# A change to a kernel

A Trainium2 kernel in raw Bass. Each change is traced through the code before it is run; then its result is given, and at the end why.

## The inputs

From the reference program:

~~~python
D_MODEL = 1024
BATCH = 1
SEQ = 256
DEPTH = 2
CTX_LEN = 256
GRID_W = 64
W_FOURIER = D_MODEL // 2
N_FOURIER_GROUPS = 4
W_SSM = D_MODEL // 2
SSM_GROUP = 16
N_SSM_GROUPS = W_SSM // SSM_GROUP
SSM_STATE = 64
DT_MIN = 1e-3
DT_MAX = 1e-1
D_FF = ((8 * D_MODEL // 3 + 255) // 256) * 256
N_EXPERTS = 8
TOP_K = 2
D_FF_EXPERT = 7 * D_MODEL // 2
N_DENSE = (DEPTH + 1) // 2
N_MOE = DEPTH // 2
OFF_SSM = W_FOURIER
OFF_GA = W_FOURIER + W_SSM
OFF_GB = OFF_GA + D_MODEL
IN_COLS = OFF_GB + D_MODEL
EPS = 1e-6
POS_BASE = 10000.0
kernel_name = 'fourier_s5_gated_moe_diffusion_block'
~~~

The reference program's inputs, by name, type and shape:

~~~text
x: float32 [1, 256, 1024]
c: float32 [1, 1024]
ctx: float32 [1, 256, 1024]
c_ctx: float32 [1024]
w_mod: float32 [2, 1024, 6144]
b_mod: float32 [2, 6144]
norm1_g: float32 [2, 1024]
norm2_g: float32 [2, 1024]
w_in: float32 [2, 1024, 3072]
w_four: float32 [2, 512, 1024]
ssm_a_re: float32 [2, 2, 32, 64]
ssm_a_im: float32 [2, 2, 32, 64]
ssm_log_dt: float32 [2, 2, 32]
ssm_b_re: float32 [2, 2, 32, 64, 16]
ssm_b_im: float32 [2, 2, 32, 64, 16]
ssm_c_re: float32 [2, 2, 32, 16, 64]
ssm_c_im: float32 [2, 2, 32, 16, 64]
ssm_d: float32 [2, 512]
w_glu_a: float32 [2, 512, 1024]
w_glu_b: float32 [2, 512, 1024]
w_out: float32 [2, 1024, 1024]
ffn_w_gate: float32 [1, 1024, 2816]
ffn_w_up: float32 [1, 1024, 2816]
ffn_w_down: float32 [1, 2816, 1024]
moe_w_router: float32 [1, 1024, 8]
moe_b_router: float32 [1, 8]
moe_w_gate: float32 [1, 8, 1024, 3584]
moe_w_up: float32 [1, 8, 1024, 3584]
moe_w_down: float32 [1, 8, 3584, 1024]
final_g: float32 [1024]
~~~

## The kernel

This version passes the check below. Parts that the changes do not touch are left out, as marked.

~~~python
from contextlib import ExitStack
import numpy as np
import concourse.bass as bass
from concourse import mybir
F32 = mybir.dt.float32
F32R = mybir.dt.float32r
I32 = mybir.dt.int32
U32 = mybir.dt.uint32
ALU = mybir.AluOpType
ACT = mybir.ActivationFunctionType
AX = mybir.AxisListType
P = 128
# ... lines 13 to 19 left out
MB = WF // P
CHUNK = 8
NCH = NT // CHUNK
ST = 64
SG = 16
# ... lines 25 to 31 left out
RING = 3
MRING = 3
SLOT = 4096
NLAG = 2 * CHUNK - 1
GW = NLAG * SG
# ... lines 37 to 39 left out
ITS = 2 * MB
# ... lines 41 to 72 left out
def program(nc, a, out, bps, cks, gds, uds, yds):
    top = ExitStack()
    with top:
        def sem(name):
            return top.enter_context(nc.semaphore(name))
        def sb(stack, name, shape, dt=F32):
            return stack.enter_context(nc.sbuf_tensor(name, shape, dt))
# ... lines 80 to 97 left out
        cond_in = sem("cond_in")
        inputs_in = sem("inputs_in")
        table_in = sem("table_in")
        raw_in = sem("raw_in")
        params_in = sem("params_in")
# ... lines 103 to 108 stand in the diff
        mod_rows_taken = sem("mod_rows_taken")
        mod_cols_done = sem("mod_cols_done")
        mod_cols_taken = sem("mod_cols_taken")
        bbar_ready = sem("bbar_ready")
        powers_made = sem("powers_made")
        bw_stored = sem("bw_stored")
        c_made = sem("c_made")
        b_masked = sem("b_masked")
        cw_stored = [sem(f"cw_stored{i}") for i in range(2)]
        lags_done = sem("lags_done")
        g_made = sem("g_made")
        g_stored = sem("g_stored")
        u_stored = sem("u_stored")
        pack_in = sem("pack_in")
        toep_in = sem("toep_in")
        y_stored = [sem(f"y_stored{i}") for i in range(2)]
# ... lines 125 to 130 left out
        w_high = sem("w_high")
# ... lines 132 to 139 left out
        mix_ready = sem("mix_ready")
# ... lines 141 to 185 left out
        def place(key):
            b, n = bank_of[key]
            if key in dense_at:
                return ps[:, b, :], dense_done, bank_free[b], dense_at[key], n
            if key in lag_at:
                return ps[:, b, :], lags_done, bank_free[b], lag_at[key], n
            return ps[:, b, :], side_done, bank_free[b], side_at[key], n
        def bank_for(pe, key):
            bank, _, free, _, n = place(key)
# ... lines 195 to 197 left out
        def arrived(eng, key):
            bank, done, free, i, _ = place(key)
            eng.wait_ge(done, i + 1)
            return bank, free
        def taken(eng, key):
            _, _, free, _, n = place(key)
# ... lines 204 to 268 left out
        zt = sb(mix, "zt", [P, CHUNK, 2, 32])
        lam1 = sb(mix, "lam1", [P, 2, 2 * 32])
        wv = sb(mix, "wv", [P, 2, 2 * 32])
        raw = sb(mix, "raw", [P, 2, 2, 32, SG])
        tmp = sb(mix, "tmp", [P, 32 * SG])
        work1 = ExitStack()
        CW1 = sb(work1, "CW1", [P, 2, 4, (CHUNK + 1) * SG])
        LB1 = sb(work1, "LB1", [P, 4, 2, 32])
        Gs1 = sb(work1, "Gs1", [P, 2, GW])
        work1.close()
        BP0 = sb(mix, "BP0", [P, 2, 4, P])
        BWs = sb(mix, "BWs", [P, 4, 2, P])
        G = sb(mix, "G", [P, KD, NT])
        pack = sb(mix, "pack", [P, MB, NT])
        GR = sb(mix, "GR", [P, 2 * SLOT])
        G2 = GR[:, 0:SLOT].rearrange("p (k t) -> p k t", k=KD)
        R3 = GR[:, SLOT:2 * SLOT]
        Q = R3.rearrange("p (a m c) -> p a m c", a=4, m=4)
# ... lines 287 to 294 left out
        BP1 = sb(prep, "BP1", [P, 2, 4, P])
# ... lines 296 to 298 left out
        CW0 = sb(work, "CW0", [P, 2, 4, (CHUNK + 1) * SG])
        LB0 = sb(work, "LB0", [P, 4, 2, 32])
        Gs0 = sb(work, "Gs0", [P, 2, GW])
        work.close()
        stage = sb(mix, "stage", [P, MB, NT])
# ... lines 304 to 310 stand in the diff
        hid = sb(ffn_whole, "hid", [P, max(PARTS), NT])
        ffn_whole.close()
        ffn = ExitStack()
        hidl = sb(ffn, "hidl", [P, max(PARTS), NT], F32R)
        hidh = sb(ffn, "hidh", [P, max(PARTS), NT], F32R)
# ... lines 316 to 340 left out
        S = sb(moe, "S", [P, 2, P])
# ... lines 342 to 371 left out
        block = top.enter_context(nc.Block())
# ... lines 373 to 388 left out
        def _(sp):
            sp.dma_start(silu_c[:], a["cT"]).then_inc(cond_in, 16)
            sp.dma_start(con[:, :], a["con"]).then_inc(inputs_in, 16)
            def ring_load(key):
# ... lines 393 to 396 left out
                if key[0] == "bp":
                    sp.wait_ge(bw_stored, 16 * 4 * (key[2] + 1))
                if key[0] == "ck":
                    for b in range(2):
                        sp.wait_ge(cw_stored[b], 16 * (4 * key[1] + 2 * (key[2] + 1)))
                if n >= RING:
# ... lines 403 to 405 left out
                    else:
                        _, done, _, at, _ = place(last_use[before])
                        sp.wait_ge(done, at + 1)
                src = tile_src(key)
                sp.dma_start(ring[n % RING][:, 0:src.shape[-1]], src).then_inc(landed[n % RING], 16)
            def pack_load(l):
                sp.wait_ge(u_stored, 16 * 4 * (l + 1))
# ... lines 413 to 416 left out
            def toep_load(l):
                sp.wait_ge(g_stored, 16 * 2 * (l + 1))
                for m in range(4):
                    _, done, _, at, _ = place(("dft2", l, m, 1))
                    sp.wait_ge(done, at + 1)
# ... lines 422 to 425 left out
            def ys_move(l, mh):
# ... lines 427 to 431 left out
                for j in range(CHUNK):
                    sp.dma_start(dv.rearrange("m (g p) (j c) -> j p (m g) c", p=SG, j=CHUNK)[j],
                                 yv[SG * j:SG * j + SG]).then_inc(y_stored[mh], 16)
                sp.wait_ge(y_stored[mh], 16 * CHUNK * (l + 1))
                sp.dma_start(pack[:, 2 * mh:2 * mh + 2, 0:CHUNK * n], dv.rearrange("m p c -> p m c")).then_inc(ys_in, 16)
# ... lines 437 to 471 left out
        @block.scalar
        def _(act):
            steps = [0]
            def link(ins):
                steps[0] += 1
                ins.then_inc(act_step, 1)
                act.wait_ge(act_step, steps[0])
# ... lines 479 to 482 left out
            act.dma_start(raw[:].rearrange("p a r c h -> p (a r c h)"), a["bc"][0]).then_inc(raw_in, 16)
# ... lines 484 to 489 left out
                nc.scalar.activation(mrow[:, t % 2, :], ps[:, 2, :], ACT.Copy).then_inc(mod_rows_taken, 1)
            def masked(l, n):
                b = n % 2
                c0 = 8 * (n // 2) + 4 * (n % 2)
                act.wait_ge(bbar_ready, l + 1)
# ... lines 495 to 508 stand in the diff
                mh, q = n // 4, n % 4
                if l == 1 and n:
                    act.wait_ge(bw_stored, 16 * n)
                for r in range(2):
# ... lines 513 to 516 left out
                if l == 1:
                    for r in range(2):
                        taken(act, ("turn", l, n, r))
                    act.dma_start(bps[mh][:, D * q:D * q + D], BWs[:].rearrange("p g r c -> p (g r c)"))\
                        .then_inc(bw_stored, 16)
            def store_reads(l, n):
                b = n % 2
# ... lines 524 to 530 stand in the diff
            def stage_u(l, m):
                key = ("u", l, m)
                bank, free = arrived(act, key)
                if l == 1 and m == 0:
                    act.wait_ge(cw_stored[0], 16 * ITS)
                    act.wait_ge(g_stored, 16 * 4)
                nc.scalar.activation(stage[:, m, :].rearrange("p (j c) -> p j c", j=CHUNK),
                                     bank.rearrange("p (c j) -> p j c", j=CHUNK), ACT.Copy).then_inc(free, 1)
                taken(act, key)
                act.dma_start(uds[l, m], stage[:, m, :]).then_inc(u_stored, 16)
            def stage_y(l, mh):
                n = NCH - HALF_C * l
                for c in range(2):
                    bank, free = arrived(act, ("Y", l, mh, c))
                    if mh == 0 and c == 0 and l == 0:
                        act.wait_ge(cw_stored[0], 16 * 4)
                        act.wait_ge(g_stored, 16 * 2)
                    if mh == 0 and c == 0 and l == 1:
                        act.wait_ge(u_stored, 16 * 8)
# ... lines 550 to 555 left out
            def root(k, l, n):
                bank, free = arrived(act, (k, l, n))
                rows = slice(ST if (l, n) == (1, 1) else 0, P)
                nc.scalar.activation(rms[rows, 0:P], bank[rows, 0:P], ACT.Sqrt, scale=1.0 / D,
                                     bias=epst[rows, 0:1]).then_inc(free, 1)
# ... lines 561 to 563 left out
            def weights_high(i):
                if i >= len(ffn_tiles):
                    return
                if i >= 2:
                    _, done, _, at, _ = place(last_use[ffn_tiles[i - 2]])
                    act.wait_ge(done, at + 1)
                n_ = stream_at[ffn_tiles[i]]
                act.wait_ge(landed[n_ % RING], 16 * (n_ // RING + 1))
                w_ = tile_src(ffn_tiles[i]).shape[-1]
                nc.scalar.activation(FWH[i % 2][:, 0:w_], ring[n_ % RING][:, 0:w_], ACT.Copy).then_inc(w_high, 1)
# ... lines 574 to 586 left out
            for l in range(DEPTH):
# ... lines 588 to 598 left out
                if l == 0:
# ... lines 600 to 605 left out
                    masked(0, 0)
                    masked(0, 1)
# ... lines 608 to 626 left out
                for m in range(8):
# ... lines 628 to 630 left out
                    if l == 0 and m < 4:
                        for i in range(2 * m, 2 * m + 2):
                            store_reads(0, i)
                        for i in range(2 * m + 2, 2 * m + 4):
                            if i < ITS:
                                masked(0, i)
                    if l == 0 and m == 4:
                        store_lags(0, 1)
                        act.wait_ge(b_masked, 2 * ITS)
                        act.dma_start(raw[:].rearrange("p a r c h -> p (a r c h)"), a["bc"][1]).then_inc(raw_in, 16)
                    if l == 0 and m == 5:
                        mod_rows(9)
                stage_y(l, 0)
                stage_y(l, 1)
                if l == 0:
                    for m in range(8):
# ... lines 647 to 663 stand in the diff
                root("ss", l, 1)
                shift(l, 1)
                if l == 0:
                    ahead = 2
                    for part, size in enumerate(PARTS):
                        m0 = part * PARTS[0]
                        for m in range(m0, m0 + size):
# ... lines 671 to 675 left out
                            if m % 2:
                                if m == m0 + size - 1:
                                    hidden_high(m, m0)
                                weights_high(ahead)
# ... lines 680 to 682 left out
                        for t in range(4):
                            weights_high(ahead)
# ... lines 685 to 694 left out
            def split(t, buf, x):
# ... lines 696 to 698 left out
                for h in range(2):
                    o = slice(HALF * h, HALF * h + HALF)
                    nc.scalar.activation(WH[buf][:, o], mring[t % MRING][:, o], ACT.Copy).then_inc(high_done, 1)
            def take_high(pas, e, what, dst):
                b, _, u = misc_use(pas, e, what)
                act.wait_ge(misc_done, u + 1)
                nc.scalar.activation(dst, ps[:, 6 + b, :], ACT.Copy).then_inc(misc_high, 1)
            def take_weights(pas, e, par):
                b, _, u = misc_use(pas, e, ("W", 0))
# ... lines 708 to 751 left out
        def _(dve):
            V = nc.vector
            steps = [0]
            def link(ins):
                steps[0] += 1
                ins.then_inc(dve_step, 1)
                dve.wait_ge(dve_step, steps[0])
# ... lines 759 to 841 left out
            def power(k0, k1, by):
# ... lines 843 to 846 left out
                x1, x2, x3, x4 = (tmp[:, P * q:P * q + 32 * cnt_].rearrange("p (k c) -> p k c", c=32) for q in range(4))
# ... lines 848 to 853 left out
            def tables(l):
# ... lines 855 to 860 left out
                dve.wait_ge(raw_in, 16 * (l + 1))
                if l:
                    dve.wait_ge(cw_stored[1], 16 * 4)
                    dve.wait_ge(g_stored, 16 * 2)
                flat = BP0[:].rearrange("p r g c -> p (r g c)")
                x1, x2, x3, x4 = (v.rearrange("p (c h) -> p c h", h=SG)
                                  for v in (tmp[:], rms[:], flat[:, 0:512], flat[:, 512:1024]))
                wr, wi = (wv[:, r, 32 * l:32 * l + 32].unsqueeze(2).to_broadcast([P, 32, SG]) for r in range(2))
                br, bi = raw[:, 0, 0], raw[:, 0, 1]
                V.tensor_tensor(x1, wr, br, ALU.mult)
                V.tensor_tensor(x2, wi, bi, ALU.mult)
                V.tensor_tensor(x3, wr, bi, ALU.mult)
                link(V.tensor_tensor(x4, wi, br, ALU.mult))
                V.tensor_tensor(br, x1, x2, ALU.subtract)
                V.tensor_tensor(bi, x3, x4, ALU.add).then_inc(bbar_ready, 1)
                dve.wait_ge(bbar_ready, l + 1)
            def spread(l, n, which, dst, ks):
                c0 = 8 * (n // 2) + 4 * (n % 2)
                cnt_ = len(ks)
                z_ = zt[:, min(ks) - 1:max(ks), :, c0:c0 + 4]
                if ks[0] > ks[-1]:
                    z_ = z_[:, ::-1]
                lam_r, lam_i = (z_[:, :, r, :].rearrange("p k g -> p g k").unsqueeze(3).to_broadcast([P, 4, cnt_, SG])
                                for r in range(2))
                v_r, v_i = (raw[:, which, r, c0:c0 + 4, :].unsqueeze(2).to_broadcast([P, 4, cnt_, SG]) for r in range(2))
                x1, x2 = (v[:, 0:4 * cnt_ * SG].rearrange("p (g k h) -> p g k h", g=4, h=SG) for v in (tmp, rms))
                V.tensor_tensor(dst[0], lam_r, v_r, ALU.mult)
                V.tensor_tensor(dst[1], lam_r, v_i, ALU.mult)
                V.tensor_tensor(x1, lam_i, v_i, ALU.mult)
                link(V.tensor_tensor(x2, lam_i, v_r, ALU.mult))
                V.tensor_tensor(dst[0], dst[0], x1, ALU.subtract)
                if which == 0:
                    return V.tensor_tensor(dst[1], dst[1], x2, ALU.add)
                return V.scalar_tensor_tensor(dst[1], x2, -1.0, dst[1], ALU.mult, ALU.subtract)
            def in_powers(l, n):
                d, b, back = n % 2, (n % 2 if l == 0 else 0), 2 - l
                c0 = 8 * (n // 2) + 4 * d
                if n >= back:
                    for r in range(2):
                        _, done, _, at, _ = place(("turn", l, n - back, r))
                        dve.wait_ge(done, at + 1)
                v = BPs[b][:].rearrange("p r g (j h) -> p r g j h", h=SG)
                j0 = 0 if d else CHUNK - 1
                for r in range(2):
                    V.tensor_copy(v[:, r, :, j0, :], raw[:, 0, r, c0:c0 + 4, :])
                js = slice(1, CHUNK) if d else slice(0, CHUNK - 1)
                ks = list(range(1, CHUNK)) if d else list(range(CHUNK - 1, 0, -1))
                spread(l, n, 0, [v[:, r, :, js, :] for r in range(2)], ks).then_inc(powers_made, 1)
                dve.wait_ge(powers_made, ITS * l + n + 1)
            def out_powers(l, n):
# ... lines 911 to 931 stand in the diff
                qs = slice(1, CHUNK + 1) if d else slice(0, CHUNK)
                ks = list(range(1, CHUNK + 1)) if d else list(range(CHUNK, 0, -1))
                spread(l, n, 1, [v[:, r, :, qs, :] for r in range(2)], ks).then_inc(c_made, 1)
                dve.wait_ge(c_made, ITS * l + n + 1)
            def lag_rows(l, mh):
                key = ("lag", l, mh)
# ... lines 938 to 943 stand in the diff
                o = SG * (CHUNK - 1)
                for m in range(2):
                    last = V.scalar_tensor_tensor(Gs[:, m, o:o + SG], con[:, C_E16:C_E16 + SG],
                                                  dskip[:, l, 2 * mh + m:2 * mh + m + 1], Gs[:, m, o:o + SG],
                                                  ALU.mult, ALU.add)
                last.then_inc(g_made, 1)
            def mod_columns(n_):
                lo, hi = (MOD_BATCH[n_ - 1] if n_ else 0), MOD_BATCH[n_]
                dve.wait_ge(mod_cols_done, hi)
                V.tensor_tensor(modf[:, 4 * lo:4 * hi, :],
                                ps[:, 3, 8 * lo:8 * hi].rearrange("p (a c) -> p a c", c=2),
                                bmodf[:, 4 * lo:4 * hi].unsqueeze(2).to_broadcast([P, 4 * (hi - lo), 2]),
                                ALU.add).then_inc(mod_cols_taken, 1)
                dve.wait_ge(mod_cols_taken, n_ + 1)
            def norm_gain(l, n_):
                o = 32 if n_ else 8
                link(V.tensor_scalar(nsc[:, 2 * l + n_], modv[:, l, o:o + 8, :], 1.0, None, ALU.add))
                link(V.tensor_tensor(nsc[:, 2 * l + n_], nsc[:, 2 * l + n_],
                                     gains[:, 2 * l + n_, :].unsqueeze(2).to_broadcast([P, KD, 2]), ALU.mult))
            def square(m, lo):
                V.tensor_tensor(aT[:, m, lo:NT], hT[:, m, lo:NT], hT[:, m, lo:NT], ALU.mult).then_inc(sq_ready, 1)
            def norm(l, n_):
                lo = CTX if (l, n_) == (1, 1) else 0
                taken(dve, ("ss", l, n_))
                rows = slice(ST if lo else 0, P)
                V.reciprocal(rms[rows, 0:P], rms[rows, 0:P]).then_inc(inv_ready, 1)
                bank, free = arrived(dve, ("inv", l, n_))
                for kk in range(KD):
                    for s_ in range(lo // CTX, 2):
                        v = slice(256 * s_, 256 * s_ + 256)
                        last = V.scalar_tensor_tensor(aT[:, kk, v], hT[:, kk, v], nsc[:, 2 * l + n_, kk, s_:s_ + 1],
# ... lines 975 to 978 left out
                if (l, n_) == (0, 1):
                    for kk in range(KD):
                        dve.wait_ge(a_high, kk + 1)
                        for s_ in range(2):
                            v = slice(256 * s_, 256 * s_ + 256)
                            last = V.scalar_tensor_tensor(aTl[:, kk, v], aT[:, kk, v], modv[:, 0, 24 + kk, s_:s_ + 1],
                                                          aTh[:, kk, v].bitcast(F32), ALU.add, ALU.subtract)
                        last.then_inc(a_ready, 1)
                    weights_low(1)
            def weights_low(i):
                if i < len(ffn_tiles):
                    s_, w_ = stream_at[ffn_tiles[i]] % RING, tile_src(ffn_tiles[i]).shape[-1]
                    dve.wait_ge(w_high, i + 1)
                    V.tensor_tensor(ringl[s_][:, 0:w_], ring[s_][:, 0:w_], FWH[i % 2][:, 0:w_].bitcast(F32),
                                    ALU.subtract).then_inc(w_low, 1)
            def hidden_low(m, m0):
                dve.wait_ge(hid_high, m + 1)
                V.tensor_tensor(hidl[:, m - m0, :], hid[:, m - m0, :],
                                hidh[:, m - m0, :].bitcast(F32), ALU.subtract).then_inc(hid_low, 1)
# ... lines 998 to 1008 left out
            for l in range(DEPTH):
# ... lines 1010 to 1015 left out
                if l == 0:
                    tables(0)
                    for k in range(ITS):
                        in_powers(0, k)
                for m in range(4):
                    for d in range(2):
                        bank, free = arrived(dve, ("E", l, m, d))
                        c0 = 8 * m + 4 * d
                        V.tensor_copy(H[:, 1:NCH + 1, :, c0:c0 + 4],
# ... lines 1025 to 1027 left out
                l8r = L8[:, 0:1, :].to_broadcast([P, 2, 32])
# ... lines 1029 to 1031 left out
                with dve.Fori(0, NCH // UN) as i:
                    for u in range(UN):
# ... lines 1034 to 1040 left out
                        V.tensor_tensor(sc1[:], sc1[:], nxt, ALU.add).then_inc(scan_step, 1)
                        dve.wait_ge(scan_step, sb0 + i * (4 * UN) + 4 * u + 3)
                        V.tensor_tensor(nxt, sc1[:], sc2[:], ALU.add).then_inc(scan_step, 1)
                    dve.wait_ge(scan_step, sb0 + i * (4 * UN) + 4 * UN)
                scans[0] = sb0 + 4 * NCH
                if l == 0:
                    mod_columns(1)
                    for k in range(ITS):
                        out_powers(0, k)
                        if k == 5:
                            lag_rows(0, 0)
                    lag_rows(0, 1)
                    tables(1)
                for m in range(8):
                    if l == 0:
                        in_powers(1, m)
# ... lines 1057 to 1065 stand in the diff
                    bank, free = arrived(dve, ("glua", l, m))
                    V.tensor_tensor(aT[:, m, t0:NT], aT[:, m, t0:NT], bank[:, 0:n_], ALU.mult).then_inc(free, 1)
                    taken(dve, ("glua", l, m))
                    g2 = G2[:, m, t0:NT].rearrange("p (c j) -> p c j", j=CHUNK)
# ... lines 1070 to 1084 stand in the diff
                norm(l, 1)
                if l == 0:
                    for b in range(2):
                        dve.wait_ge(cw_stored[b], 16 * ITS)
                    dve.wait_ge(g_stored, 16 * 4)
# ... lines 1090 to 1113 left out
            link(V.tensor_tensor(lg[:], ps[:, 7, 0:16].rearrange("p (a e) -> p a e", a=2),
                                 brt[:].unsqueeze(1).to_broadcast([P, 2, NE]), ALU.add))
# ... lines 1116 to 1119 left out
            V.tensor_tensor(wt[:, :, 0:1], mx[:, :, 1:2], mx[:, :, 0:1], ALU.subtract).then_inc(top_ready, 1)
# ... lines 1121 to 1124 left out
            V.tensor_tensor(sel[:], oh[:, :, 0, :], oh[:, :, 1, :], ALU.add).then_inc(sel_ready, 1)
            dve.wait_ge(weights_exp, 1)
            link(V.tensor_scalar(wt[:, :, 2:3], wt[:, :, 1:2], 1.0, None, ALU.add))
            link(V.reciprocal(wt[:, :, 2:3], wt[:, :, 2:3]))
            link(V.tensor_tensor(wt[:, :, 3:4], wt[:, :, 1:2], wt[:, :, 2:3], ALU.mult))
            for t in range(2):
                link(V.tensor_scalar(comb[:, t, 0:NE], oh[:, t, 0, :], wt[:, t, 2:3], None, ALU.mult))
                link(V.scalar_tensor_tensor(comb[:, t, 0:NE], oh[:, t, 1, :], wt[:, t, 3:4], comb[:, t, 0:NE],
                                            ALU.mult, ALU.add))
# ... lines 1134 to 1147 left out
            def split(t, buf, x):
                if t >= TILES:
                    t, x = t - TILES, x + 1
                for h in range(2):
                    o = slice(HALF * h, HALF * h + HALF)
                    dve.wait_ge(high_done, x * (2 * TILES) + 2 * t + h + 1)
                    V.tensor_tensor(WL[buf][:, o], mring[t % MRING][:, o], WH[buf][:, o].bitcast(F32),
                                    ALU.subtract).then_inc(low_done, 1)
            def take_low(pas, e, what, x, high, low):
                b, _, u = misc_use(pas, e, what)
# ... lines 1158 to 1160 left out
                V.tensor_tensor(low, ps[:, 6 + b, :], high.bitcast(F32), ALU.subtract).then_inc(misc_taken[b], 1)
            highs = [m_ for m_ in misc_order if m_[0] in "TG"]
            def scatter(pas, e, j):
                b, _, u = misc_use(pas, e, ("S", j))
# ... lines 1165 to 1174 left out
            def experts(pas):
# ... lines 1176 to 1212 left out
                b, n, _ = misc_use(pas, "after", ("S", 3))
# ... lines 1214 to 1217 left out
                experts(1)
            V.tensor_tensor(fin, hT[:, :, CTX:NT], hT[:, :, CTX:NT], ALU.mult).then_inc(sq_ready, 1)
            dve.wait_ge(root_ready, 1)
            link(V.reciprocal(rms[:, 0:SEQ], rms[:, 0:SEQ]))
            link(V.tensor_tensor(fin, hT[:, :, CTX:NT],
# ... lines 1223 to 1228 stand in the diff
            def mod_sums(t):
                n = stream_at[("mod", 0, t)]
                pe.wait_ge(landed[n % RING], 16 * (n // RING + 1))
                if t:
                    pe.wait_ge(mod_rows_taken, t)
                wv = ring[n % RING][:].rearrange("p (k c) -> p k c", k=KD)
                for k in range(KD):
                    g = 32 * (k % 4)
                    last = mm(ps[g:g + 2, 2, :], silu_c[:, k, :], wv[:, k, :],
                              start=(k < 4), stop=(k >= 4), skip_group_check=True)
                last.then_inc(mod_rows_done, 1)
            def mod_turn(t):
# ... lines 1241 to 1243 left out
                for q in range(4):
                    last = mm(ps[:, 3, 8 * t + 2 * q:8 * t + 2 * q + 2], mrow[:, t % 2, P * q:P * q + P],
                              con[:, C_SEL:C_SEL + 2], start=True, stop=True)
                last.then_inc(mod_cols_done, 1)
            def turn(l, n):
                b = n % 2 if l == 0 else 0
                pe.wait_ge(powers_made, ITS * l + n + 1)
                for r in range(2):
                    bank = bank_for(pe, ("turn", l, n, r))
                    for g in range(4):
                        last = nc.tensor.transpose(bank[:, P * g:P * g + P], BPs[b][:, r, g, :], ident)
                    last.then_inc(side_done, 1)
            def lags(l, n):
                b = n % 2
                mh, q = n // 4, n % 4
                pe.wait_ge(c_made, ITS * l + n + 1)
                pe.wait_ge(b_masked, 2 * (ITS * l + n + 1))
                bank = bank_for(pe, ("lag", l, mh)) if q == 0 else place(("lag", l, mh))[0]
                o = GW * (q // 2) + (SG * (CHUNK - 1) if q % 2 else 0)
                s_ = 0 if q % 2 else SG
# ... lines 1264 to 1270 stand in the diff
            pe.wait_ge(mod_bank_zero, 1)
            mod_sums(0)
            pe.wait_ge(inputs_in, 6 * 16)
            mod_sums(1)
# ... lines 1275 to 1284 left out
            def product(key, pairs, cols=NT, blocks=None):
                bank = bank_for(pe, key)
                for k, (w, x) in enumerate(pairs):
                    if blocks:
                        pe.wait_ge(blocks[0], blocks[1] + k + 1)
                    last = mm(bank[:, 0:cols], w, x, start=(k == 0), stop=(k == len(pairs) - 1))
                last.then_inc(place(key)[1], 1)
            def split_product(key, wh, wl, xh, xl, n, blocks, tile):
                bank = bank_for(pe, key)
                for k in range(n):
                    if blocks:
                        pe.wait_ge(a_high, k + 1)
                    mm(bank, wh[:, k, :], xh[:, k, :], start=(k == 0), stop=False)
                for k in range(n):
                    if blocks:
                        pe.wait_ge(blocks[0], blocks[1] + k + 1)
                    mm(bank, wh[:, k, :], xl[:, k, :], start=False, stop=False)
                pe.wait_ge(w_low, tile)
                for k in range(n):
                    last = mm(bank, wl[:, k, :], xh[:, k, :], start=False, stop=(k == n - 1))
                last.then_inc(place(key)[1], 1)
            def sums(l, n):
                g0 = 2 if (l, n) == (1, 1) else 0
                bank = bank_for(pe, ("ss", l, n))
                for k in range(KD):
                    pe.wait_ge(sq_ready, KD * (2 * l + n) + k + 1)
                    for g in range(g0, 4):
                        last = mm(bank[32 * g:32 * g + 32, 0:P], ones[:, 0:32], aT[:, k, P * g:P * g + P],
                                  start=(k == 0), stop=(k == KD - 1))
                last.then_inc(dense_done, 1)
                rows = slice(32 * g0, P)
# ... lines 1316 to 1321 left out
            for l in range(DEPTH):
# ... lines 1323 to 1352 left out
                pe.wait_ge(pack_in, 16 * CHUNK * (l + 1))
# ... lines 1354 to 1357 left out
                for m in range(4):
# ... lines 1359 to 1361 left out
                    for d in range(2):
                        bank = bank_for(pe, ("E", l, m, d))
                        for g in range(4):
                            for r in range(2):
                                o = (2 * g + r) * NCH
                                for c in range(2):
                                    rows = slice(ST * c, ST * c + ST)
# ... lines 1369 to 1398 left out
                for name, tile in ((("gb", 4),) if l == 0 else (("ga", 2), ("gb", 4))):
                    for h in range(2):
                        w = slot(("w_in", l, tile + h))[:].rearrange("p (k c) -> p k c", k=KD)
                        for m in range(4):
                            product((name, l, 4 * h + m),
                                    [(w[:, k, P * m:P * m + P], aT[:, k, t0:NT]) for k in range(KD)], n_)
                            if l == 0 and h == 0:
                                if m == 0:
                                    mod_turn(8)
                                lags(0, 2 * m)
                                lags(0, 2 * m + 1)
# ... lines 1410 to 1414 left out
                for mh in range(2):
                    w = slot(("ck", l, mh))[:].rearrange("p (m d r g c) -> p m d r g c", m=2, d=2, r=2, g=4)
                    banks = [bank_for(pe, ("Y", l, mh, c)) for c in range(2)]
                    if mh == 0:
                        pe.wait_ge(scan_step, 4 * NCH * (l + 1))
                    for i in range(8):
                        m, g = 2 * mh + i // 4, i % 4
                        for d in range(2):
                            for r in range(2):
                                for c in range(2):
                                    rows = slice(ST * c, ST * c + ST)
                                    o_ = banks[c][:, NCH * i:NCH * i + NCH]
                                    h_ = H[rows, 0:NCH, r, 8 * m + 4 * d + g]
# ... lines 1428 to 1430 left out
                                    mm(o_, w[rows, i // 4, d, r, g, :], h_, start=((i, d, r) == (0, 0, 0)),
                                       stop=False, skip_group_check=True)
                    if mh == 0:
                        pe.wait_ge(toep_in, 16 * CHUNK * (l + 1))
                    for i in range(8):
                        m, g = 2 * mh + i // 4, i % 4
                        for c in range(2):
                            q = 8 * m + 2 * g + c
                            last = mm(banks[c][:, NCH * i:NCH * i + NCH], R3[:, P * q:P * q + P],
# ... lines 1440 to 1448 left out
                        turn(1, m)
                if l == 0:
                    mod_sums(10)
                for name in ("glub", "glua"):
                    w = slot(("w_" + name[:3] + "_" + name[3], l, 0))[:].rearrange("p (k c) -> p k c", k=MB)
# ... lines 1454 to 1461 stand in the diff
                        mod_sums(11)
                if l == 0:
                    mod_turn(11)
                pe.wait_ge(mix_ready, 8 * l + 8)
                for h in range(2):
                    w = slot(("w_out", l, h))[:].rearrange("p (k c) -> p k c", k=KD)
# ... lines 1468 to 1475 stand in the diff
                if l == 0:
                    for i_, (name, _, t) in enumerate(ffn_tiles):
                        pe.wait_ge(w_high, i_ + 1)
                        part = int(name[-1]) if name[-1] in "01" else None
                        w_ = tile_src(ffn_tiles[i_]).shape[-1]
# ... lines 1481 to 1501 left out
            for t in range(2):
                for k in range(KD):
                    last = mm(ps[:, 7, NE * t:NE * t + NE], aT[:, k, CTX + P * t:CTX + P * t + P], wrt[:, k, :],
# ... lines 1505 to 1514 left out
            mm(ps[:, 7, 16:24], tri, sel[:, 0, :], start=True, stop=True)
            mm(ps[:, 7, 24:32], ones, sel[:, 0, :], start=True, stop=False)
            mm(ps[:, 7, 24:32], tri, sel[:, 1, :], start=False, stop=True)
            mm(ps[:, 7, 32:40], ones, sel[:, 0, :], start=True, stop=False)
            mm(ps[:, 7, 32:40], ones, sel[:, 1, :], start=False, stop=True).then_inc(rank_done, 1)
            pe.wait_ge(ftok_ready, 4)
            pe.wait_ge(count_ready, 1)
            def misc(pas, e, what):
                b, n, _ = misc_use(pas, e, what)
# ... lines 1524 to 1552 left out
            def experts(pas):
# ... lines 1554 to 1558 left out
                for g in range(2):
                    b, n, _ = misc_use(pas, "before", ("G", g))
                    pe.wait_ge(misc_taken[b], n + 1)
                with pe.Fori(0, NE // 2) as i:
                    for par in range(2):
                        e = i * 2 + par
                        x = e + NE * pas
                        for t, (kind, c) in enumerate(moe_order):
                            buf = (par + t) % 2
                            high = x * (2 * TILES) + 2 * t
                            if kind == "down":
# ... lines 1570 to 1572 left out
                                b, n, _ = misc_use(pas, e, ("T", c))
                                pe.wait_ge(misc_taken[b], n + 1)
                            else:
# ... lines 1576 to 1579 left out
                                if kind == "gate" and c == 0 and par:
                                    for g in range(2):
                                        b, n, _ = misc_use(pas, e - 1, ("G", g))
# ... lines 1583 to 1619 left out
                    for g in range(2):
                        b, n, _ = misc_use(pas, e, ("G", g))
# ... lines 1622 to 1697 left out
~~~

## The check

Each version is built for the chip and then run in the instruction-level simulator with its race detector on. The run must end, and the outputs must be finite and agree with the reference within bounds. A version can fail by a data race, a semaphore race, a deadlock, NaN or inf, wrong values, a read of memory that it has not written, or a refusal by the build. The simulator fills memory that was never written with NaN and refuses most reads of bytes that still belong to an earlier tile.

## Change 1, to the kernel above

~~~diff
--- before.py
+++ after.py
@@ -103,6 +103,7 @@
         landed = [sem(f"landed{i}") for i in range(RING)]
         dve_step = sem("dve_step")
         act_step = sem("act_step")
+        pool_step = sem("pool_step")
         silu_c_ready = sem("silu_c_ready")
         mod_bank_zero = sem("mod_bank_zero")
         mod_rows_done = sem("mod_rows_done")
@@ -304,7 +305,12 @@
         sc1 = sb(mix, "sc1", [P, 2, 32])
         sc2 = sb(mix, "sc2", [P, 2, 32])
         mix.close()
-        BPs, CWs, LBs, Gss = [BP0, BP1], [CW0, CW1], [LB0, LB1], [Gs0, Gs1]
+        BPs, Gss = [BP0, BP1], [Gs0, Gs1]
+        CW_N, LB_N = 8 * (CHUNK + 1) * SG, 4 * 2 * 32
+        CWs = [[CW0[:], CW1[:]], [R3[:, CW_N * b:CW_N * b + CW_N].rearrange("p (r g c) -> p r g c", r=2, g=4) for b in range(2)]]
+        LBs = [[LB0[:], LB1[:]], [R3[:, 2 * CW_N + LB_N * b:2 * CW_N + LB_N * b + LB_N]
+                                  .rearrange("p (g r c) -> p g r c", g=4, r=2) for b in range(2)]]
+        PT = [R3[:, 2 * CW_N + 2 * LB_N + 512 * q:2 * CW_N + 2 * LB_N + 512 * q + 512] for q in range(2)]
         pack4 = pack[:].rearrange("p m (g c) -> p m g c", g=8)
         sg = sb(mid, "sg", [P, 2, NT])
         ffn_whole = ExitStack()
@@ -495,14 +501,13 @@
                 if l == 0 and n == 0:
                     act.wait_ge(u_stored, 16 * 4)
                 if l == 1 and n == 0:
-                    for mh in range(2):
-                        act.wait_ge(y_stored[mh], 16 * CHUNK)
-                if l == 1 and n == 1:
-                    act.wait_ge(bw_stored, 16 * ITS)
+                    for c in range(2):
+                        _, done, _, at, _ = place(("Y", 0, 1, c))
+                        act.wait_ge(done, at + 1)
                 if n >= 2:
                     act.wait_ge(lags_done, ITS * l + n - 1)
                 for c in range(2):
-                    nc.scalar.activation(LBs[b][:].rearrange("p g r (c h) -> p c r g h", c=2)[:, c],
+                    nc.scalar.activation(LBs[l][b].rearrange("p g r (c h) -> p c r g h", c=2)[:, c],
                                          raw[:, 0, :, c0:c0 + 4, :], ACT.Copy,
                                          scale=con[:, C_MC + c:C_MC + c + 1]).then_inc(b_masked, 1)
             def turned(l, n):
@@ -524,7 +529,7 @@
                 o = 0 if n % 2 == 0 else SG
                 act.wait_ge(c_made, ITS * l + n + 1)
                 act.dma_start(cks[2 * l + n // 4][:, D * (n % 4):D * (n % 4) + D].rearrange("p (a c) -> p a c", a=8),
-                              CWs[b][:].rearrange("p r g c -> p (r g) c")[:, :, o:o + P]).then_inc(cw_stored[b], 16)
+                              CWs[l][b].rearrange("p r g c -> p (r g) c")[:, :, o:o + P]).then_inc(cw_stored[b], 16)
             def store_lags(l, mh):
                 act.wait_ge(g_made, 2 * l + mh + 1)
                 act.dma_start(gds[l, 2 * mh:2 * mh + 2].rearrange("m p c -> p m c"), Gss[mh][:]).then_inc(g_stored, 16)
@@ -647,17 +652,20 @@
                         turned(1, m)
                     mod_rows(10)
                 for m in range(8):
-                    if l == 0 and m >= 4:
-                        masked(1, m - 4)
-                        store_reads(1, m - 4)
+                    if l == 0 and m >= 2:
+                        masked(1, m - 2)
+                        store_reads(1, m - 2)
                     evac(("glub", l, m), aT[:, m, t0:NT], ACT.Sigmoid, n)
                 if l == 0:
                     mod_rows(11)
-                    act.wait_ge(mix_ready, 8)
-                    weights_high(0)
-                    for k in range(4, 8):
+                    for k in range(6, 8):
                         masked(1, k)
                         store_reads(1, k)
+                    act.wait_ge(mix_ready, 8)
+                    act.wait_ge(lags_done, 2 * ITS)
+                    for b in range(2):
+                        act.wait_ge(cw_stored[b], 16 * ITS)
+                    weights_high(0)
                     for mh in range(2):
                         store_lags(1, mh)
                     weights_high(1)
@@ -911,21 +919,15 @@
                 d, b = n % 2, n % 2
                 c0 = 8 * (n // 2) + 4 * d
                 if n == 0:
-                    if l == 0:
-                        dve.wait_ge(u_stored, 16 * 4)
-                    else:
-                        for mh in range(2):
-                            dve.wait_ge(y_stored[mh], 16 * CHUNK)
+                    dve.wait_ge(u_stored, 16 * 4)
                 if n == 1:
                     for r in range(2):
                         _, done, _, at, _ = place(("turn", l, ITS - 1, r))
                         dve.wait_ge(done, at + 1)
-                    if l == 1:
-                        dve.wait_ge(bw_stored, 16 * ITS)
                 if n >= 2:
                     dve.wait_ge(lags_done, ITS * l + n - 1)
                     dve.wait_ge(cw_stored[b], 16 * (4 * l + n // 2))
-                v = CWs[b][:].rearrange("p r g (k h) -> p r g k h", h=SG)
+                v = CWs[0][b].rearrange("p r g (k h) -> p r g k h", h=SG)
                 q0 = 0 if d else CHUNK
                 V.tensor_copy(v[:, 0, :, q0, :], raw[:, 1, 0, c0:c0 + 4, :])
                 V.tensor_scalar(v[:, 1, :, q0, :], raw[:, 1, 1, c0:c0 + 4, :], -1.0, None, ALU.mult)
@@ -938,6 +940,9 @@
                 Gs = Gss[mh]
                 if l:
                     dve.wait_ge(g_stored, 16 * 2)
+                    dve.wait_ge(bw_stored, 16 * ITS)
+                    for h in range(2):
+                        dve.wait_ge(y_stored[h], 16 * CHUNK)
                 bank, free = arrived(dve, key)
                 V.tensor_copy(Gs[:].rearrange("p m c -> p (m c)"), bank[:, 0:2 * GW]).then_inc(free, 1)
                 taken(dve, key)
@@ -1057,9 +1062,6 @@
                     taken(dve, ("ga", l, m))
                     bank, free = arrived(dve, ("ya", l, m))
                     V.tensor_tensor(G[:, m, t0:NT], G[:, m, t0:NT], bank[:, 0:n_], ALU.mult).then_inc(free, 1)
-                if l == 0:
-                    for k in range(4):
-                        out_powers(1, k)
                 for m in range(8):
                     taken(dve, ("glub", l, m))
                     taken(dve, ("gb", l, m))
@@ -1070,15 +1072,12 @@
                     link(V.tensor_tensor(g2, g2, aT[:, m, t0:NT].rearrange("p (j c) -> p c j", j=CHUNK)[:, :, ::-1], ALU.mult))
                     V.tensor_tensor(G[:, m, t0:NT], G[:, m, t0:NT], G2[:, m, t0:NT], ALU.add).then_inc(mix_ready, 1)
                 if l == 0:
-                    lag_rows(1, 0)
+                    for mh in range(2):
+                        lag_rows(1, mh)
                 for m in range(8):
                     residual(("out", l, m), l, m, 16, t0)
-                    if l == 0 and m < 4:
-                        out_powers(1, 4 + m)
                     if l == 0 and m == 4:
                         weights_low(0)
-                    if l == 0 and m == 5:
-                        lag_rows(1, 1)
                 if l == 0:
                     mod_columns(2)
                     norm_gain(0, 1)
@@ -1223,6 +1222,49 @@
                                  rms[:, 0:SEQ].unsqueeze(1).to_broadcast([P, KD, SEQ]), ALU.mult))
             V.tensor_tensor(fin, fin,
                             gains[:, 4, :].unsqueeze(2).to_broadcast([P, KD, SEQ]), ALU.mult).then_inc(out_ready, 1)
+        @block.gpsimd
+        def _(pool):
+            G_ = nc.gpsimd
+            steps = [0]
+            def link(ins):
+                steps[0] += 1
+                ins.then_inc(pool_step, 1)
+                pool.wait_ge(pool_step, steps[0])
+            def out_powers(n):
+                d, b = n % 2, n % 2
+                c0 = 8 * (n // 2) + 4 * d
+                if n >= 2:
+                    pool.wait_ge(lags_done, ITS + n - 1)
+                    pool.wait_ge(cw_stored[b], 16 * (4 + n // 2))
+                v = CWs[1][b].rearrange("p r g (k h) -> p r g k h", h=SG)
+                q0 = 0 if d else CHUNK
+                qs = slice(1, CHUNK + 1) if d else slice(0, CHUNK)
+                z_ = zt[:, 0:CHUNK, :, c0:c0 + 4]
+                if not d:
+                    z_ = z_[:, ::-1]
+                lam_r, lam_i = (z_[:, :, r, :].rearrange("p k g -> p g k").unsqueeze(3).to_broadcast([P, 4, CHUNK, SG])
+                                for r in range(2))
+                c_r, c_i = (raw[:, 1, r, c0:c0 + 4, :] for r in range(2))
+                v_r, v_i = (c.unsqueeze(2).to_broadcast([P, 4, CHUNK, SG]) for c in (c_r, c_i))
+                x1, x2 = (t.rearrange("p (g k h) -> p g k h", g=4, h=SG) for t in PT)
+                o_r, o_i = v[:, 0, :, qs, :], v[:, 1, :, qs, :]
+                G_.tensor_copy(v[:, 0, :, q0, :], c_r)
+                G_.tensor_copy(v[:, 1, :, q0, :], c_i)
+                G_.tensor_tensor(o_r, lam_r, v_r, ALU.mult)
+                G_.tensor_tensor(x1, lam_i, v_i, ALU.mult)
+                G_.tensor_tensor(o_i, lam_r, v_i, ALU.mult)
+                link(G_.tensor_tensor(x2, lam_i, v_r, ALU.mult))
+                G_.tensor_tensor(o_r, o_r, x1, ALU.add)
+                G_.tensor_tensor(o_i, o_i, x2, ALU.subtract).then_inc(c_made, 1)
+                pool.wait_ge(c_made, ITS + n + 1)
+            pool.wait_ge(bbar_ready, 2)
+            pool.wait_ge(raw_in, 16 * 2)
+            link(G_.tensor_scalar(raw[:, 1, 1], raw[:, 1, 1], -1.0, None, ALU.mult))
+            for c in range(2):
+                _, done, _, at, _ = place(("Y", 0, 1, c))
+                pool.wait_ge(done, at + 1)
+            for n in range(ITS):
+                out_powers(n)
         @block.tensor
         def _(pe):
             mm = nc.tensor.matmul
@@ -1264,7 +1306,7 @@
                 for r in range(2):
                     for g in range(4):
                         rows = slice(32 * g, 32 * g + 32)
-                        last = mm(bank[rows, o:o + P], LBs[b][:, g, r, :], CWs[b][:, r, g, s_:s_ + P],
+                        last = mm(bank[rows, o:o + P], LBs[l][b][:, g, r, :], CWs[l][b][:, r, g, s_:s_ + P],
                                   start=(q == 0 and r == 0), stop=(q == 3 and r == 1), skip_group_check=True)
                 last.then_inc(lags_done, 1)
             pe.wait_ge(silu_c_ready, 1)
@@ -1454,8 +1496,10 @@
                     pe.wait_ge(ys_in, 16 * 2 * (l + 1))
                     for m in range(8):
                         product((name, l, m), [(w[:, k, P * m:P * m + P], pack[:, k, 0:CHUNK * n]) for k in range(MB)], n_)
-                        if l == 0 and name == "glub" and m >= 4:
-                            lags(1, m - 4)
+                        if l == 0 and name == "glub" and m >= 2:
+                            lags(1, m - 2)
+                        if l == 0 and name == "glua" and m in (1, 3):
+                            lags(1, 6 + m // 2)
                         if l == 0 and name == "glub" and m == 0:
                             mod_turn(10)
                     if l == 0 and name == "glub":
@@ -1468,8 +1512,6 @@
                     for m in range(4):
                         product(("out", l, 4 * h + m),
                                 [(w[:, k, P * m:P * m + P], G[:, k, t0:NT]) for k in range(KD)], n_)
-                        if l == 0 and h == 0:
-                            lags(1, 4 + m)
                 sums(l, 1)
                 if l == 1:
                     pe.wait_ge(a_ready, 4 * KD)
~~~

### Trace

1. The diff, hunk by hunk.
 - New semaphore `pool_step`.
 - `CWs` and `LBs` gain a layer index. Layer 1 moves into `R3`, as does the scratch pair `PT`.
 - `masked`: the layer-1 guard becomes completion of `("Y", 0, 1, c)`, and the n == 1 `bw_stored` wait goes.
 - `store_reads` reads `CWs[l][b]`.
 - ACT runs `masked(1, ·)` and `store_reads(1, ·)` from glub m = 2, with 6 and 7 afterwards. New waits stand before `weights_high(0)`.
 - DVE `out_powers` serves layer 0 only. `lag_rows` gains `bw_stored` and `y_stored` waits, and both layer-1 calls follow the mix loop.
 - A new Pool program makes the layer-1 powers and increments `c_made`.
 - PE `lags` uses the new views, in glub m = 2..7 and glua m = 1, 3.

2. Space and shapes. `R3` has 4096 fp32 columns. `CW_N` = 8·9·16 = 1152, two make 2304. `LB_N` = 256, two make 512, so 2816. `PT` adds 2·512 = 1024, so 3840. The views stay inside. `x1` needs 4·8·16 = 512, exactly one `PT`. `CWs[l][b][:, r, g, :]` has 144 columns and `s_:s_ + P` ends at most at 16+128 = 144. `LBs[l][b][:, g, r, :]` is 32 columns for 32 output partitions. All fit.

3. Who still uses `R3`? Layer-0 Y products read `R3[:, P * q:P * q + P]` up to q = 31. Pool waits for both `("Y", 0, 1, c)` before its first write there, and ACT does the same in `masked(1, 0)`. The Trainium skill's TensorE page has matmuls start and complete in program order, so the earlier mh = 0 reads are finished too. The next writer, `toep_load(1)`, waits `g_stored` ≥ 64. ACT issues the last two of those stores after `lags_done` ≥ 16 and `cw_stored[b]` ≥ 128, so every PE and DMA reader of the new views is done. `PT` is covered by `c_made` ≥ 16 in `store_reads(1, 7)`. Closed.

4. Pool arithmetic. `raw[:, 1, 1]` is negated in place after `raw_in` ≥ 32, with a linked wait. The old form gave o_r = λr·cr − λi·ci and o_i = −(λr·ci + λi·cr). With ci' = −ci, Pool gives λr·cr + λi·ci' and λr·ci' − λi·cr, the same. The q0 column copies ci', equal to the old −1.0 scaling. For even n, `z_[:, ::-1]` runs powers 8..1 into `slice(0, CHUNK)`; odd n runs 1..8 into `slice(1, CHUNK + 1)`. Both match the old `ks`. No layer-1 DVE reader of `raw[:, 1, 1]` remains in the printed lines.

5. Pool hazards. Do the final add and subtract see x1 and x2? `link` waits on the x2 product. Each Q7 core takes instructions in order and touches its own 16 partitions, and the GPSIMD page of the Trainium skill ties completion to all eight cores, so o_r, o_i, x1 and x2 are complete. The next trip's `PT` writes follow `pool.wait_ge(c_made, ITS + n + 1)`. Operands are SBUF fp32 with three free dimensions; none is in PSUM. `raw` for layer 1 is ordered by `raw_in`. The body of `tables` that precedes `bbar_ready` is partly left out, but the wait for `bbar_ready` ≥ 2 puts Pool behind all of it.

6. Is `c_made` raced by two producers? DVE makes counts 1..8 and waits for each. `tables(1)` runs after that and makes `bbar_ready` 2, which Pool awaits before count 9. Increments are therefore ordered, and Pool alone makes 9..16. Closed.

7. Buffer turnover. Pool n = 2 waits `lags_done` ≥ 9 and `cw_stored[0]` ≥ 80: four layer-0 stores plus store 0. n = 3 waits 10 and `cw_stored[1]` ≥ 80. n = 7 waits 14 and 112: seven stores, numbers 1, 3, 5 of layer 1 included. ACT `masked(1, 2)` waits `lags_done` ≥ 9, so LB slot 0 was read. The counts agree.

8. Cycle between PE, ACT and Pool. At m = 2 ACT masks 0, waits for `c_made` 9 (Pool needs Y, `bbar_ready` 2 and `raw_in` 32), stores, and evacuates glub 2; PE runs `lags(1, 0)` after product glub 2. At m = 5 ACT's `masked(1, 3)` needs lag 1, issued after glub 3, which ACT need not evacuate first for that lag; Pool n = 3 needs lag 1 and store 1. At m = 7 ACT needs lag 3, issued after glub 5. After the loop `mod_rows(11)` needs `mod_sums(11)`, which PE issues before glua. `masked(1, 6)` needs lag 4 (after glub 6) and `masked(1, 7)` lag 5 (after glub 7). PE `lags(1, 6)` and `lags(1, 7)` at glua m = 1, 3 follow. glua banks are freed by DVE's mix loop, which no longer waits for powers. ACT's `mix_ready` wait comes only after its masks. No cycle in these.

9. PSUM for `("lag", 1, 1)`. `lags(1, 4)` calls `bank_for` at glub m = 6, while `lag_rows(1, 0)`, which frees the first lag bank, now effectively bounds any reuse: it runs after the mix loop, which needs every glua product. If both lag keys had one bank, PE would wait at glub 6 for a release that needs glua, a deadlock. Formerly lag 4 came after the first out product, after that release was reachable. The `bank_of` lines are left out. The printed `turn` keys take a bank for each r, and `("lag", 1, 0)` and `("lag", 1, 1)` are distinct keys with no printed product outside the fixed mod banks between them and the turns except dense ones. Nothing printed puts them in one bank, and nothing excludes it. The question stays open.

10. Order of uses within a bank. The key `("lag", 1, 1)` moves ahead of glua and out products. If a lag bank were shared with those, the unaltered use numbers would no longer match issue order. The separate `lag_at` and `dense_at` tables do not settle this, since `bank_free[b]` counts per bank. It rests on the same left-out lines.

11. `Gs` overlays. `CW1`, `LB1`, `Gs1` start where `BP0` later starts: 1152+256 = 1408, so `Gs1` takes columns 1408..1887, inside `BWs` (1024..2047), if allocation is a plain stack. `lag_rows(1, ·)` now waits `bw_stored` ≥ 128, all eight stores. `Gs0` may lie under `stage`; both `y_stored` ≥ 128 waits are there. `g_stored` ≥ 32 covers the layer-0 `Gs` readers. The waits removed with `out_powers(1, ·)` have reappeared where they are needed.

12. FFN overlays. `weights_high(0)` now follows `lags_done` 16, `cw_stored` 128 and, through `store_reads(1, 7)`, `c_made` 16, so `raw`, `zt` and `R3` are finished. `weights_low(0)` waits for `w_high`. `store_lags(1, mh)` needs `g_made` 3 and 4; DVE makes both before its residuals, before it waits on `w_high`. No loop there.

13. Weighing. Data, sign, counts and overlay lifetimes close. The only serious risk is a deadlock through one shared lag bank, resting on unseen assignments. The riskiest new access, Pool and ACT writing into `R3`, is closed in front by the `("Y", 0, 1, c)` waits and behind by `act.wait_ge(lags_done, 2 * ITS)` and `act.wait_ge(cw_stored[b], 16 * ITS)` before `store_lags`. A pass is forecast.

Verdict before the run: it passes the check (chance of passing: 73 in 100).

### Result

The version passed the check. It also gave the right result on a Trainium2 chip.

## Why change 1 passed

A near version failed with a data race:

~~~text
RaceCondition: Single-core race (core 0)
WRITE(FWH0) without proper synchronization with prior op READ(GR) that updates cw_stored0 to 128, but this WRITE only waited on cw_stored0 >= 112. The prior op is SDMA packets on HWDGE queue of Activation (qActDynamicHW) engines 0,1,2,3,4,5,6,7,8,9,10,11,12,13,14,15 (#34 on engine 0).
Prior Instruction I-1015 : ACT DMACopy wait:S[c_made]>=15 out=[dt.float32@cks_set+1574912:[[4096, 128], [128, 8], [1, 128]]] in=[dt.float32@GR_set+4096:[[8192, 128], [144, 8], [1, 128]]] queue=qActDynamicHW mode=Copy oob_is_err=True cce_op=AluOpType.bypass single_packet=False ant_dge_precooked=True  update:S[cw_stored0]+=16
[cut]
~~~

From that version to this one:

~~~diff
--- before.py
+++ after.py
@@ -663,4 +663,7 @@
                         store_reads(1, k)
                     act.wait_ge(mix_ready, 8)
+                    act.wait_ge(lags_done, 2 * ITS)
+                    for b in range(2):
+                        act.wait_ge(cw_stored[b], 16 * ITS)
                     weights_high(0)
                     for mh in range(2):
~~~

The easiest place to break is the end of the new layer-1 views. `CWs[1]`, `LBs[1]` and `PT` now lie in `R3`, a part of `GR`. The left-out lines place `FWH`, but the near run's message shows that the `FWH0` write meets a read of `GR`.

The message's prior op waits `S[c_made]>=15` and reads from `GR_set+4096`. That is the DMA of `store_reads(1, 6)`, since `ITS * l + n + 1` = 8 + 6 + 1, reading `CWs[1][0]`. It brings `cw_stored0` to 128. The write is likely the activation in `weights_high(0)`.

ACT issued both, but issuing a DMA does not complete it: the skill page on DMA says the full semaphore count shows completion. The near version had only 112, the value Pool awaits for n = 6 in `pool.wait_ge(cw_stored[b], 16 * (4 + n // 2))`.

The differing lines order both kinds of reader. `act.wait_ge(cw_stored[b], 16 * ITS)` waits for 128 on each semaphore, and `act.wait_ge(lags_done, 2 * ITS)` waits for PE's sixteenth lag product. The message shows only the store's race; an unordered `lags` read was not run.

In front, the `("Y", 0, 1, c)` waits in ACT and Pool keep layer 0's reads of `R3` ahead of the new writes.

The trace in hindsight. The forecast was right. Step 12 decided it: `weights_high(0)` follows `cw_stored` 128, which is what the near run lacked.

Step 3 is false in "The next writer, `toep_load(1)`, waits `g_stored` ≥ 64". By the message, `FWH0` shares bytes with `GR`, and `weights_high(0)` runs before the `store_lags(1, mh)` calls that bring `g_stored` to 64. The same new waits cover it.

Steps 9 and 10 rested on left-out bank assignments; the pass settles, for the simulated build, that no deadlock comes of them. Step 11's `stage` overlay was also a guess. The counts in steps 2, 7 and 8 recount correctly.

To carry over. When work buffers move into a region that a later tile overlays, find the first later writer of those bytes under any name, and check that, if it is a compute instruction as here, its own waits or a chain of waits behind them put it after the completion of every DMA that reads them, even a DMA issued by the same engine.
